# A change to a kernel

A Trainium2 kernel in Tile. Each change is traced through the code before it is run; then its result is given, and at the end why.

## The inputs

From the reference program:

~~~python
D_MODEL = 1024
BATCH = 1
SEQ = 2048
DEPTH = 1
CHUNK = 64
MIX_WIDTH = D_MODEL
HG_WIDTH = MIX_WIDTH // 2
HG_HEAD_DIM = 128
HG_HEADS = HG_WIDTH // HG_HEAD_DIM
S5_WIDTH = MIX_WIDTH - HG_WIDTH
S5_GROUP = 16
S5_GROUPS = S5_WIDTH // S5_GROUP
S5_STATE = 64
IN_WIDTH = 4 * HG_WIDTH + S5_WIDTH
D_FF = ((8 * D_MODEL // 3) + 127) // 128 * 128
CONV_WIDTH = 3
EPS = 1e-6
DT_MIN = 1e-3
DT_MAX = 1e-1
kernel_name = "hgrn2_s5_parallel_hybrid_block"
_drawn_inputs = setup_inputs
def setup_inputs(seed: int = 0) -> dict:
    key = jax.random.key(seed)
    ks = jax.random.split(key, 24)
    f32 = jnp.float32
    def nrm(k, shape, s):
        return jax.random.normal(k, shape, f32) * s
    def gain(k, shape):
        return 1.0 + 0.02 * jax.random.normal(k, shape, f32)
    a_im = jnp.broadcast_to(jnp.pi * jnp.arange(S5_STATE, dtype=f32), (DEPTH, S5_GROUPS, S5_STATE))
    return {
        "x": nrm(ks[0], (BATCH, SEQ, D_MODEL), 1.0),
        "in_norm_g": gain(ks[1], (DEPTH, D_MODEL)),
        "w_in": nrm(ks[2], (DEPTH, D_MODEL, IN_WIDTH), D_MODEL ** -0.5),
        "hg_lb": nrm(ks[3], (DEPTH + 1, HG_WIDTH), 0.1),
        "hg_norm_g": gain(ks[4], (DEPTH, HG_WIDTH)),
        "s5_a_re": -0.5 * jnp.exp(nrm(ks[5], (DEPTH, S5_GROUPS, S5_STATE), 0.02)),
        "s5_a_im": jnp.array(a_im),
        "s5_log_dt": jax.random.uniform(ks[6], (DEPTH, S5_GROUPS), f32, math.log(DT_MIN), math.log(DT_MAX)),
        "s5_b_re": nrm(ks[7], (DEPTH, S5_GROUPS, S5_STATE, S5_GROUP), (2 * S5_GROUP) ** -0.5),
        "s5_b_im": nrm(ks[8], (DEPTH, S5_GROUPS, S5_STATE, S5_GROUP), (2 * S5_GROUP) ** -0.5),
        "s5_c_re": nrm(ks[9], (DEPTH, S5_GROUPS, S5_GROUP, S5_STATE), S5_STATE ** -0.5),
        "s5_c_im": nrm(ks[10], (DEPTH, S5_GROUPS, S5_GROUP, S5_STATE), S5_STATE ** -0.5),
        "s5_d": nrm(ks[11], (DEPTH, S5_WIDTH), 1.0),
        "s5_w_glu": nrm(ks[12], (DEPTH, S5_WIDTH, S5_WIDTH), S5_WIDTH ** -0.5),
        "s5_b_glu": nrm(ks[13], (DEPTH, S5_WIDTH), 0.01),
        "w_out": nrm(ks[14], (DEPTH, MIX_WIDTH, D_MODEL), MIX_WIDTH ** -0.5),
        "ffn_norm_g": gain(ks[15], (DEPTH, D_MODEL)),
        "w_up": nrm(ks[16], (DEPTH, D_MODEL, 2 * D_FF), D_MODEL ** -0.5),
        "conv_w": nrm(ks[17], (DEPTH, CONV_WIDTH, 2 * D_FF), CONV_WIDTH ** -0.5),
        "conv_b": nrm(ks[18], (DEPTH, 2 * D_FF), 0.01),
        "w_down": nrm(ks[19], (DEPTH, D_FF, D_MODEL), D_FF ** -0.5),
        "final_norm_g": gain(ks[20], (D_MODEL,)),
    }
def setup_inputs(seed=0):
    import zlib
    import numpy as np
    out = dict(_drawn_inputs(seed))
    spreads = {}
    factors = {'in_norm_g': 2.828,
     'hg_norm_g': 6.844,
     's5_a_re': 8.0,
     's5_b_re': 3.457,
     's5_b_im': 3.448,
     's5_c_re': 3.442,
     's5_c_im': 3.46,
     's5_b_glu': 8.0,
     'ffn_norm_g': 4.178,
     'conv_b': 8.0,
     'final_norm_g': 2.953}
    for name, (base, spread) in spreads.items():
        noise = np.random.default_rng([zlib.crc32(name.encode()), seed]).standard_normal(out[name].shape)
        drawn = base * np.exp(spread * noise) if base else spread * noise
        out[name] = __import__('jax').numpy.asarray(drawn.astype(out[name].dtype))
    for name, factor in factors.items():
        out[name] = (out[name] * factor).astype(out[name].dtype)
    return out
~~~

## The kernel

This version passes the check below. Parts that the changes do not touch are left out, as marked.

~~~python
import math
from collections import defaultdict
from contextlib import ExitStack
import numpy as np
import concourse.bass as bass
from concourse import mybir
F32 = mybir.dt.float32
F32R = mybir.dt.float32r
I32 = mybir.dt.int32
AF = mybir.ActivationFunctionType
ALU = mybir.AluOpType
PSUM = bass.MemoryType.PSUM
DRAM = bass.MemoryType.DRAM
P = 128
SEQ = 2048
D = 1024
KT = D // P
HALF = 1024
BLK = 512
# ... lines 20 to 23 left out
NCH = HALF // TS
# ... lines 25 to 27 left out
C_HGG, C_LB0, C_LB1, C_BGL, C_FFG, C_ING = 0, 4, 8, 12, 16, 24
C_CW = 32
C_CB = C_CW + 3 * 44
NPAR = C_CB + 44
# ... lines 32 to 37 left out
def _body(ctx, tc, A, out, dbg=None):
    nc = tc.nc
    VE, SC, GP, PE = nc.vector, nc.scalar, nc.gpsimd, nc.tensor
    dma = nc.sync.dma_start
    def tt(eng, o, a, b, op):
        eng.tensor_tensor(o, a, b, op=op)
    def mul(o, a, b, eng=VE):
        eng.tensor_tensor(o, a, b, op=ALU.mult)
    def add(o, a, b, eng=VE):
        eng.tensor_tensor(o, a, b, op=ALU.add)
    def sub(o, a, b, eng=VE):
        eng.tensor_tensor(o, a, b, op=ALU.subtract)
    def ts(o, a, s1, op0, s2=None, op1=None, eng=VE):
        if op1 is None:
            eng.tensor_scalar(o, a, s1, None, op0=op0)
        else:
            eng.tensor_scalar(o, a, s1, s2, op0=op0, op1=op1)
    def stt(o, a, s, b, op0, op1, eng=VE):
        eng.scalar_tensor_tensor(o, a, s, b, op0=op0, op1=op1)
    dp = ctx.enter_context(tc.tile_pool(name="dram", bufs=1, space=DRAM))
    u_d = dp.tile([512, TS, 2 * NCH], F32, name="u_d")
    y_d = dp.tile([512, TS, 2 * NCH], F32, name="y_d")
    og_d = dp.tile([512, SEQ], F32, name="og_d")
# ... lines 61 to 66 stand in the diff
    sm = ctx.enter_context(tc.tile_pool(name="sm", bufs=2))
    xp = ctx.enter_context(tc.tile_pool(name="xp", bufs=4, side="right"))
    ident = cp.tile([P, P], F32, name="ident")
    mask = cp.tile([P, P], I32, name="mask")
    par = cp.tile([P, NPAR], F32, name="par")
    rst = cp.tile([P, SEQ // P], F32, name="rst")
    def x_tile(dt=F32):
        return xp.tile([P, D], dt, tag="x", name="xt")
    def rsqrt_mean(ss, n, width, tag, out=None, pool=None):
        pool = pool or sm
        v = pool.tile([P, n], F32, tag=tag + "v", name="rs_v")
        ts(v, ss, 1.0 / width, ALU.mult, EPS, ALU.add)
        yi = pool.tile([P, n], I32, tag=tag + "i", name="rs_i")
        ts(yi, v.bitcast(I32), 1, ALU.logical_shift_right)
        y = out if out is not None else pool.tile([P, n], F32, tag=tag + "y", name="rs_y")
        ts(y.bitcast(I32), yi, -1.0, ALU.mult, float(0x5F3759DF), ALU.add)
        t = pool.tile([P, n], F32, tag=tag + "t", name="rs_t")
        for _ in range(3):
            stt(t, y, -0.5, y, ALU.mult, ALU.mult)
            mul(t, t, v)
            stt(y, t, 1.5, y, ALU.add, ALU.mult)
# ... lines 88 to 103 stand in the diff
    def xn_tiles(pool, tb, tag):
        return [[pool.tile([P, 4, BLK], F32R, tag=f"{tag}{p}{tb}{kh}", name=f"{tag}{p}{tb}{kh}") for kh in range(2)]
                for p in "hl"]
    def first_tiles():
        return [[[fa.tile([P, BLK], F32R, tag=f"n{p}{kh}{q}", name=f"n{p}") for q in range(4)] for kh in range(2)]
                for p in "hl"]
    p2w = ExitStack()
    p2 = ctx.enter_context(ExitStack())
    ps_pj = p2.enter_context(tc.tile_pool(name="ps_pj", bufs=2, space=PSUM))
    ps_s5 = p2.enter_context(tc.tile_pool(name="ps_s5", bufs=2, space=PSUM))
    with ExitStack() as p1:
        p1l = ExitStack()
        xnp = p1l.enter_context(tc.tile_pool(name="xnp", bufs=1))
        cs = p1l.enter_context(tc.tile_pool(name="cs", bufs=1))
        wp = p1l.enter_context(tc.tile_pool(name="wp", bufs=2))
        sp = p1.enter_context(tc.tile_pool(name="sp", bufs=1, side="right"))
        hp = p1.enter_context(tc.tile_pool(name="hp", bufs=1, side="right"))
        ps_tr = p1.enter_context(tc.tile_pool(name="ps_tr", bufs=2, space=PSUM))
        ps_od = p1.enter_context(tc.tile_pool(name="ps_od", bufs=2, space=PSUM))
        def x_load(blk, tags=None):
            xs = []
            for j in range(4):
                src = A["xt"][blk, j]
                if tags is None:
                    xt = x_tile()
                    dma(xt, src)
                    xs += halves(xt)
                else:
                    for i in range(2):
                        xs.append(hp.tile([P, BLK], F32, tag=tags[j], name="xt_" + tags[j], bufs=2))
                        dma(xs[-1], src[:, i * BLK : (i + 1) * BLK])
            return xs
        def x_square(xs):
            acc = hp.tile([P, BLK], F32, tag="ks", name="xacc")
            for k in range(KT):
                sq = hp.tile([P, BLK], F32, tag=("vt", "kst")[k % 2], name="sq") if k else acc
                SC.activation(sq, xs[k], AF.Square)
# ... lines 141 to 143 left out
        def x_rstd(acc):
            ps = ps_tr.tile([P, 4], F32, tag="tr", name="ps_ss")
            for i in range(4):
                PE.matmul(ps[:, i : i + 1], acc[:, i * P : (i + 1) * P], ones, start=True, stop=True)
            return rsqrt_mean(ps, 4, D, "x")
        def x_spread(r, tb):
            VE.tensor_copy(rc[tb], r)
            ps = ps_tr.tile([P, 4, P], F32, tag="tr", name="ps_r")
            for i in range(4):
                PE.transpose(ps[:, i], r[:, i : i + 1].to_broadcast([P, P]), ident)
            SC.activation(rx[tb], ps.rearrange("p i t -> p (i t)"), AF.Copy)
        def x_split(xs, xn, k):
            g = par[:, C_ING + k : C_ING + k + 1]
            h = xn[0][k // 4][:, k % 4]
            SC.activation(h, xs[k], AF.Copy, scale=g)
            stt(xn[1][k // 4][:, k % 4], xs[k], g, h.bitcast(F32), ALU.mult, ALU.subtract)
        def load_w(cb, n=1, between=(), hf=0):
            wh = wp.tile([P, KT * P], F32R, tag="wh", name="wh")
            wl = wp.tile([P, KT * P], F32R, tag="wl", name="wl")
            if hf and cb >= 4:
# ... lines 164 to 166 left out
            raw = wp.tile([P, KT * P], F32, tag="wraw", name="wraw")
            for i in range(n):
                q = slice(i * D // n, (i + 1) * D // n)
                dma(raw[:, q], A["win"][cb].rearrange("p k c -> p (k c)")[:, q])
                split(raw[:, q], wh[:, q], wl[:, q], VE)
                if between:
                    between[i]()
            if cb >= 4:
                GP.dma_start(ws_d[cb - 4][:, 0], wh.bitcast(F32))
                GP.dma_start(ws_d[cb - 4][:, 1], wl.bitcast(F32))
            return wh, wl
        def project(w, xn, pool=ps_pj, tag="pj"):
            wh, wl = w
            ps = pool.tile([P, BLK], F32, tag=tag, name="ps_pj")
            for kt in range(KT):
# ... lines 182 to 184 left out
                PE.matmul(ps, a, xh, start=(kt == 0), stop=False)
                PE.matmul(ps, a, xl, start=False, stop=False)
                PE.matmul(ps, b, xh, start=False, stop=(kt == KT - 1))
            return ps
        def dve_exp(o, x, n, tag):
# ... lines 190 to 194 left out
            ts(k, k, magic, ALU.subtract)
            stt(xc, k, -0.693359375, xc, ALU.mult, ALU.add)
            stt(xc, k, 2.12194440e-4, xc, ALU.mult, ALU.add)
            p = cs.tile([P, n], F32, tag=tag + "c", name="ex_c", bufs=1)
            ts(p, xc, EXP_C[7], ALU.mult)
            for i in range(6, 0, -1):
                stt(p, p, EXP_C[i], xc, ALU.add, ALU.mult)
            ki = cs.tile([P, n], I32, tag=tag + "d", name="ex_d", bufs=1)
            ts(ki, k, 127.0, ALU.add, 8388608.0, ALU.mult)
            stt(o, p, 1.0, ki.bitcast(F32), ALU.add, ALU.mult)
        def dve_sincos(co, si, ph, n, tag):
# ... lines 206 to 210 left out
            ts(k, k, magic, ALU.subtract)
# ... lines 212 to 215 left out
            stt(r, k, -c1, ph, ALU.mult, ALU.add)
            stt(r, k, -c2, r, ALU.mult, ALU.add)
            stt(r, k, -c3, r, ALU.mult, ALU.add)
            mul(r2, r, r)
            ts(s, r2, 1.0 / 362880, ALU.mult)
            stt(s, s, -1.0 / 5040, r2, ALU.add, ALU.mult)
            stt(s, s, 1.0 / 120, r2, ALU.add, ALU.mult)
            stt(s, s, -1.0 / 6, r2, ALU.add, ALU.mult)
# ... lines 224 to 226 left out
            stt(c, c, 1.0 / 40320, r2, ALU.add, ALU.mult)
            stt(c, c, -1.0 / 720, r2, ALU.add, ALU.mult)
            stt(c, c, 1.0 / 24, r2, ALU.add, ALU.mult)
            stt(c, c, -0.5, r2, ALU.add, ALU.mult)
# ... lines 231 to 246 left out
            sub(a, a, b)
            mul(co, a, sg)
        def cmul(o_re, o_im, ar, ai, br, bi, tmp, eng=VE, neg_im=False):
            mul(o_re, ar, br, eng)
            mul(tmp, ai, bi, eng)
            sub(o_re, o_re, tmp, eng)
            mul(o_im, ar, bi, eng)
            mul(tmp, ai, br, eng)
            if neg_im:
                stt(o_im, o_im, -1.0, tmp, ALU.mult, ALU.subtract, eng)
            else:
                add(o_im, o_im, tmp, eng)
# ... lines 259 to 261 left out
        def lower_bound():
            l8 = cs.tile([P, 8], F32, tag="l8", name="l8", bufs=1)
            mx = cs.tile([P, 4], F32, tag="lmx", name="lmx", bufs=1)
            tt(VE, mx, par[:, C_LB0 : C_LB0 + 4], par[:, C_LB1 : C_LB1 + 4], ALU.max)
            sub(l8[:, 0:4], par[:, C_LB0 : C_LB0 + 4], mx)
            sub(l8[:, 4:8], par[:, C_LB1 : C_LB1 + 4], mx)
# ... lines 268 to 293 left out
        def s5_params():
# ... lines 295 to 309 left out
            GP.memset(pw[0][:, :, 0:1], 1.0)
            GP.memset(pw[1][:, :, 0:1], 0.0)
# ... lines 312 to 321 left out
            for s in range(8):
                GP.tensor_copy(pr[0][:, :, s], pw[0][:, :, 7 - s])
# ... lines 324 to 353 left out
            def renorm(c, s, w):
                t1 = big("z2", [P, n, w])
                t2 = big("zi", [P, n, w])
# ... lines 357 to 377 left out
        class S5:
# ... lines 379 to 406 left out
                ps = ps_s5.tile([P, BLK], F32, tag="s5", name="ps_wt")
# ... lines 408 to 413 left out
            def scan(self):
                p0 = self.p0
                b = ps_s5.tile([P, 2, 2, NCH], F32, tag="s5", name="ps_b")
# ... lines 417 to 425 left out
                t2 = sp.tile([P, 2, 2, NCH], F32, tag="z2", name="z2")
# ... lines 427 to 432 left out
                t3 = sp.tile([P, 2, 2, NCH + 1], F32, tag="z2", name="z3")
# ... lines 434 to 442 left out
                self.x = x = sp.tile([P, 2, 2, NCH], F32, tag="xs", name="xs")
# ... lines 444 to 472 left out
                    kp = ps_s5.tile([32, 2, P], F32, tag="s5", name="ps_k")
# ... lines 474 to 497 left out
                y = ps_s5.tile([P, 2, 2, NCH], F32, tag="s5", name="ps_y")
# ... lines 499 to 510 left out
        class Unit:
# ... lines 512 to 537 left out
                self.kt = kt = hp.tile([P, 4, 3, 64], F32, tag="kt", name="kt", bufs=2)
# ... lines 539 to 567 left out
            def flip(self, src, tag, bufs, scale=None):
                ps = ps_tr.tile([P, 4, P], F32, tag="tr", name="ps_" + tag)
                for i in range(4):
                    PE.transpose(ps[:, i], src[:, i], ident)
                dst = hp.tile([P, 4, P], F32, tag=tag, name=tag, bufs=bufs)
                if scale is None:
                    SC.activation(dst, ps, AF.Copy)
                else:
                    for i in range(4):
                        SC.activation(dst[:, i], ps[:, i], AF.Copy, scale=scale[:, i : i + 1])
                return dst
# ... lines 579 to 584 left out
                z = hp.tile([P, BLK], F32, tag="on", name="z")
# ... lines 586 to 588 left out
            def states(self):
# ... lines 590 to 592 left out
                self.st = st = hp.tile([P, 3, P], F32, tag="st", name="st")
# ... lines 594 to 597 left out
                for i in range(4):
                    dst = c if i == 3 else st[:, i]
# ... lines 600 to 604 left out
            def outputs(self):
# ... lines 606 to 613 left out
                ss = sm.tile([P, 4], F32, tag="oss", name="oss")
# ... lines 615 to 618 left out
                self.on = on = hp.tile([P, 4, P], F32, tag="on", name="on")
# ... lines 620 to 629 left out
        def y_gelu(b):
            ys = []
            for j in range(2):
# ... lines 633 to 638 left out
                SC.activation(w, y, AF.Square)
                ts(w, w, GA * 0.044715, ALU.mult, GA, ALU.add)
                mul(w, w, y)
                SC.activation(w, w, AF.Sigmoid)
                mul(y, y, w)
                ys.append(y)
            return ys
        todo = defaultdict(list)
        def at(slot, fn, *args):
            todo[slot].append((fn, args))
        for hf in range(2):
            for h in range(HEADS):
                s0 = 40 * hf + 8 + 8 * h
                for tb in range(2):
                    u = Unit(h, hf, tb)
                    todo["unit", hf, h, tb] = u
# ... lines 655 to 661 left out
            for bt in range(8):
                s0 = 40 * hf + 10 + (27 * bt + 6) // 8
                b = S5(hf, bt)
# ... lines 665 to 674 left out
        GP.memset(ones, 1.0)
        dma(par, A["par"])
        x0 = []
        xn = [xn_tiles(xnp, 0, "x"), None]
        def x_first(j):
            xt = x_tile()
            dma(xt, A["xt"][0, j])
            x0.extend(halves(xt))
# ... lines 683 to 686 left out
        dma(ident, A["ident"])
        acc = x_square(x0)
        dma(mask, A["mask"])
        for i in range(2):
            GP.memset(attms[i], 0.0)
        GP.memset(inj, 0.0)
        uorder = [(0, 0), (1, 0), (2, 0), (3, 0), (2, 1), (3, 1), (0, 1), (1, 1)]
        fetch = {0: 2, 1: 3, 4: 0, 5: 1, 6: 4, 38: 0, 39: 1}
        for hf in range(2):
            for n in range(40):
                slot = 40 * hf + n
                cb, tb = uorder[n] if n < 8 else (n // 2, n % 2)
                if slot == 39:
                    nxt = xn_tiles(xnp, 0, "x")
                    for k in range(KT):
                        x_split(x0, nxt, k)
                ps = project(W[cb], xn[tb], *((ps_s5, "s5") if slot in (2, 3) else ()))
                nf = fetch.get(n, n // 2 + 1 if n >= 8 and n % 2 == 0 else None)
                if nf is not None and slot < 78:
                    W[nf] = load_w(nf, 2 if slot < 2 else 1, hf=int(slot >= 38))
                if slot == 0:
                    x_spread(x_rstd(acc), 0)
                if n == 1:
                    if hf == 0:
                        x1 = x_load(1, ("k", "eb", "vn", "gs"))
                    xn[1] = xn_tiles(xnp, 1, "x")
                    for k in range(KT):
# ... lines 714 to 723 left out
                if slot == 39:
                    xn[0] = nxt
                    x1 = x_load(3)
                    x_spread(r1, 0)
                if cb < 4:
# ... lines 729 to 733 left out
                    c0 = hf * NCH + tb * 64
                    dma(u_d[cb * P : (cb + 1) * P, :, c0 : c0 + 64], t)
                else:
                    h, kind = (cb - 4) // 4, (cb - 4) % 4
                    u = todo["unit", hf, h, tb]
                    (u.gate, u.query, u.value, u.gatez)[kind](ps)
                for fn, args in todo.pop(slot, ()):
# ... lines 741 to 749 left out
                if slot == 77:
                    graw = []
                    for cb in range(4):
                        if cb % 2 == 0:
                            raw = x_tile()
                        graw.append(halves(raw)[cb % 2])
                        dma(graw[cb], A["wglu"][cb].rearrange("p k c -> p (k c)"))
                    oraw = {}
                    for kt in range(2):
                        raw = sp.tile([P, D], F32, tag="wt", name="oraw", bufs=2)
                        dma(raw, A["wout"][kt])
                        oraw[kt] = halves(raw)
                    for kt, tags in enumerate((("tw", "te"), ("zi", "z2"), ("z", "kr"), ("ug", "mt"), ("tv", "tv"), ("k", "k")), 2):
# ... lines 763 to 769 left out
        for cb in range(4):
            split(graw[cb], wg[0][cb], wg[1][cb], VE)
        def y_split(y):
            gp = [wop.tile([P, 4, BLK], F32R, tag=f"g{p}", name=f"g{p}") for p in range(2)]
            for kt in range(4):
                split(y[kt // 2][:, (kt % 2) * BLK : (kt % 2 + 1) * BLK], gp[0][:, kt], gp[1][:, kt], VE)
            return gp
        def glu_mm(gp, cb, pool, tag):
            ps = pool.tile([P, BLK], F32, tag=tag, name="ps_glu")
            for kt in range(4):
                a = wg[0][cb][:, kt * P : (kt + 1) * P]
                PE.matmul(ps, a, gp[0][:, kt], start=(kt == 0), stop=False)
                PE.matmul(ps, a, gp[1][:, kt], start=False, stop=False)
                PE.matmul(ps, wg[1][cb][:, kt * P : (kt + 1) * P], gp[0][:, kt], start=False, stop=(kt == 3))
            return ps
        def split_out(kt, raws, eng):
            for j in range(2):
                q = slice(j * BLK, (j + 1) * BLK)
                split(raws[j], wo[0][kt][:, q], wo[1][kt][:, q], eng)
        g0 = y_split(y0)
        wo = [[None] * KT, [None] * KT]
        for kt in (2, 3, 4, 5, 0, 1, 6, 7):
            for p in range(2):
                wo[p][kt] = wop.tile([P, D], F32R, name=f"wo{p}{kt}")
        for kt in range(4):
            split_out(kt, oraw[kt], VE)
        pglu = []
        for n, slot in enumerate(sorted(k for k in todo if not isinstance(k, tuple))):
            for fn, args in todo[slot]:
                fn(*args)
            pglu.append(glu_mm(g0, n, *((ps_pj, "pj") if n < 2 else (ps_s5, "s5"))))
            if n == 1:
                for kt in range(4, KT):
                    split_out(kt, oraw[kt], VE)
        while len(pglu) < 4:
            n = len(pglu)
            pglu.append(glu_mm(g0, n, *((ps_pj, "pj") if n < 2 else (ps_s5, "s5"))))
# ... lines 807 to 813 left out
    mx = p2.enter_context(tc.tile_pool(name="mx", reuse_waits="tile", bufs=2, side="right"))
    p2.enter_context(p2w)
    ps_o = p2.enter_context(tc.tile_pool(name="ps_o", reuse_waits="tile", bufs=4, space=PSUM))
    def og_parts(b):
        parts = [[], []]
        for h in range(HEADS):
            if h % 2 == 0:
                og = x_tile()
            oq = og[:, (h % 2) * BLK : (h % 2 + 1) * BLK]
            dma(oq, og_d[h * P : (h + 1) * P, b * BLK : (b + 1) * BLK])
            for p in range(2):
                parts[p].append(mx.tile([P, BLK], F32R, tag=f"m{p}{h}", name="ogp", bufs=1))
            split(oq, parts[0][h], parts[1][h], VE if b == 0 and h < 2 else GP)
        return parts
    def glu_out(y, cb, ps, parts):
        z = mx.tile([P, BLK], F32, tag="junk" if cb % 2 else "z", name="z", bufs=1)
        SC.activation(z, ps, AF.Sigmoid, bias=par[:, C_BGL + cb : C_BGL + cb + 1])
# ... lines 831 to 834 left out
        SC.activation(hv, zv, AF.Copy)
        sub(zp[1].rearrange("p (c s) -> p c s", s=TS), zv, hv.bitcast(F32))
        for p in range(2):
            parts[p].append(zp[p])
    def out_tile(b, i, parts, ss, weave=(), then=None):
        weave = list(weave)
        t0 = b * BLK + i * P
        xt = mx.tile([P, D], F32, tag="x2", name="x2")
        dma(xt, A["x"][t0 : t0 + P, :])
        tq = slice(i * P, (i + 1) * P)
        pss = [ps_o.tile([P, BLK], F32, tag="o", name="ps_out") for _ in range(2)]
        for kt in range(KT):
            for lp, rp, first, last in ((0, 0, kt == 0, False), (0, 1, False, False), (1, 0, False, kt == KT - 1)):
                for nh in range(2):
                    PE.matmul(pss[nh], parts[lp][kt][:, tq], wo[rp][kt][:, nh * BLK : (nh + 1) * BLK],
                              start=first, stop=last)
            if weave and kt % 2:
                weave.pop(0)()
        if then:
            then()
        for nh in range(2):
            q = slice(nh * BLK, (nh + 1) * BLK)
            add(xt[:, q], xt[:, q], pss[nh])
# ... lines 858 to 876 stand in the diff
            h = pool.tile([P, BLK], F32R, tag="wh", name="uh", bufs=8)
            l = pool.tile([P, BLK], F32R, tag="wl", name="ul", bufs=8)
            split(s, h, l, eng)
# ... lines 880 to 892 stand in the diff
        }
        return made, [ops[k] for k in MAKE]
    def raw_up(f):
        raws = []
        for j in range(2):
            raw = W3["pool"].tile([P, D], F32, tag="raw", name="uraw", bufs=3)
            dma(raw, A["wup"][2 * f + j].rearrange("p k c -> p (k c)"))
            raws.append(halves(raw))
        return raws
    def first_up():
# ... lines 903 to 916 stand in the diff
        if b < 3:
            parts[b + 1] = [[], []]
        else:
            W3["raw"] = []
            for j in range(4):
# ... lines 922 to 930 stand in the diff
                if i == 0:
                    y = y_gelu(b + 1)
# ... lines 933 to 946 stand in the diff
        p3w.close()
        return
    with ExitStack() as p3:
        pa = p3.enter_context(ExitStack())
        pa.enter_context(p3w)
        fb = pa.enter_context(tc.tile_pool(name="fb", reuse_waits="tile", bufs=1))
        fx = pa.enter_context(tc.tile_pool(name="fx", reuse_waits="tile", bufs=6, side="right"))
        ps_c = pa.enter_context(tc.tile_pool(name="ps_c", reuse_waits="tile", bufs=2, space=PSUM))
# ... lines 955 to 1000 stand in the diff
        def product(ps, w, t, fresh, weave=()):
            weave = list(weave)
            for kt in range(4):
                a = w[0][:, kt * P : (kt + 1) * P]
                b = w[1][:, kt * P : (kt + 1) * P]
                for l, r, first, end in ((a, t[0], kt == 0, False), (a, t[1], False, False), (b, t[0], False, kt == 3)):
                    PE.matmul(ps, l, r[kt], start=(fresh and first), stop=end, skip_group_check=not fresh)
                if weave:
                    weave.pop(0)()
        def conv(hf, cb, cin):
            if hf == 0:
                GP.memset(cin[:, 0:2], 0.0)
                GP.tensor_copy(halo[:, cb], cin[:, HALF : HALF + 2])
            else:
                GP.tensor_copy(cin[:, 0:2], halo[:, cb])
            c = wide()[:, 0:HALF]
            tap = [par[:, C_CW + 44 * j + cb : C_CW + 44 * j + cb + 1] for j in range(3)]
            SC.activation(c, cin[:, 2 : HALF + 2], AF.Identity, scale=tap[2], bias=par[:, C_CB + cb : C_CB + cb + 1])
            stt(c, cin[:, 1 : HALF + 1], tap[1], c, ALU.mult, ALU.add)
            stt(c, cin[:, 0:HALF], tap[0], c, ALU.mult, ALU.add)
            return c
        def unit(hf, f, w, tok, order, after, weave):
            bank = {k: ps_c.tile([P, BLK], F32, tag=k, name="ps_" + k) for k in ("u", "v", "w")}
            cg, cv = wide(), wide()
            lo, hi = slice(2, BLK + 2), slice(BLK + 2, HALF + 2)
            u, v, p2_ = bank["u"], bank["v"], bank["w"]
            done = {
                "P1": lambda: SC.activation(cg[:, lo], u, AF.Copy),
                "P5": lambda: SC.activation(cv[:, hi], v, AF.Copy),
                "P6": lambda: SC.activation(cg[:, hi], u, AF.Copy),
                "P2": lambda: add(cg[:, lo], cg[:, lo], p2_),
                "P7": lambda: add(cv[:, hi], cv[:, hi], u),
                "P3": lambda: add(cg[:, hi], cg[:, hi], v),
                "P4": lambda: SC.activation(cv[:, lo], u, AF.Copy),
            }
            home = {"P1": u, "P6": u, "P7": u, "P4": u, "P5": v, "P3": v, "P2": p2_}
            seen, gate = set(), None
            for k in order:
                product(home[k], w[k], tok[FACTOR[k]], k in ("P1", "P5", "P2"), weave.get(k, ()))
                done[k]()
                seen.add(k)
                if gate is None and {"P1", "P2", "P3", "P5", "P6"} <= seen:
                    gate = conv(hf, 2 * f, cg)
                    SC.activation(gate, gate, AF.Silu)
                if after:
                    after.pop(0)()
            val = conv(hf, 2 * f + 1, cv)
            mul(val, gate, val)
            (GP.dma_start if hf and f == NF - 1 else dma)(gv_d[f, :, hf * HALF : (hf + 1) * HALF], val)
# ... lines 1050 to 1058 stand in the diff
                last = f == NF - 1
                if not (hf and last):
                    raws = raw_up((f + 1) % NF)
                    w_next, ops = unit_weights(*raws)
# ... lines 1063 to 1082 stand in the diff
        fd = p3.enter_context(tc.tile_pool(name="fd", reuse_waits="tile", bufs=1))
        ps_d = p3.enter_context(tc.tile_pool(name="ps_d", reuse_waits="tile", bufs=1, space=PSUM))
        accs = []
        def load_acc(c):
            for m in range(2):
                t0 = (4 * c + 2 * m) * P
                dma(accs[c][m], h_d[t0 : t0 + 2 * P, :].rearrange("(i p) d -> p i d", p=P))
        def acc_of(t):
            return accs[t // 4][t % 4 // 2][:, t % 2]
        for n in range(8, NW):
            for p in "hl":
                fd.tile([P, BLK], F32R, tag=f"d{p}{n}", name="d" + p)
        fd.tile([P, 2, BLK // 2], F32R, tag="gh", name="gvh", bufs=NV)
        for c in range(4):
            accs.append([fd.tile([P, 2, D], F32, tag=f"acc{c}{m}", name="accp") for m in range(2)])
        fd.tile([P, 2, BLK], F32, tag="gr", name="graw", bufs=2)
        fd.tile([P, 2, BLK // 2], F32R, tag="gl", name="gvl", bufs=NV)
        slots = {"w": 0}
        def w_pair():
            n = slots["w"] % NW
            slots["w"] += 1
            if n < 8:
                return [fa.tile([P, BLK], F32R, tag=f"n{p}{n // 4}{n % 4}", name="d" + p) for p in "hl"]
            return [fd.tile([P, BLK], F32R, tag=f"d{p}{n}", name="d" + p) for p in "hl"]
        def v_pair():
            return [fd.tile([P, 2, BLK // 2], F32R, tag="g" + p, name="gv" + p, bufs=NV) for p in "hl"]
        def down_weights(fs):
            made, raw, src = {}, [], {}
            def load():
                for f in fs:
                    raw.append(halves(x_tile()))
                    dma(raw[-1][0], A["wdown"][f][:, 0:BLK])
                    dma(raw[-1][1], A["wdown"][f][:, BLK:D])
            def sums():
                (b11, b12), (b21, b22) = raw
                t1, t2, t4 = (fd.tile([P, BLK], F32, tag="ws", name="ws", bufs=6) for _ in range(3))
                sub(t1, b12, b11, GP)
                sub(t2, b22, t1, GP)
                sub(b12, b22, b12, GP)
                sub(t4, b21, t2, GP)
                src.update(P1=b11, P2=b21, P3=b22, P4=t4, P5=t1, P6=t2, P7=b12)
            def put(k):
                made[k] = w_pair()
                split(src[k], *made[k], VE)
            return made, load, sums, put
        def gated_tokens(pairs, c, eng):
            made, raw, tmp = {}, [], {}
            H2 = BLK // 2
            def load():
                for odd in range(2):
                    r = fd.tile([P, 2, BLK], F32, tag="gr", name="graw", bufs=2)
                    for j in range(2):
                        dma(r[:, j], gv_d[2 + 2 * pairs[j] + odd, :, c * BLK : (c + 1) * BLK])
                    raw.append((r[:, :, 0:H2], r[:, :, H2:BLK]))
            def put(k, t, eng):
                made[k] = v_pair()
                split(t, *made[k], eng)
            def summed(k, a, b, op):
                tmp[k] = fd.tile([P, 2, H2], F32, tag="gs", name="gs", bufs=3)
                tt(eng, tmp[k], a, b, op)
                put(k, tmp[k], VE)
            ops = {
                "P1": lambda: put("P1", raw[0][0], VE),
                "P5": lambda: summed("P5", raw[0][1], raw[1][1], ALU.add),
                "P6": lambda: summed("P6", tmp["P5"], raw[0][0], ALU.subtract),
                "P2": lambda: put("P2", raw[1][0], VE),
                "P7": lambda: summed("P7", raw[0][0], raw[0][1], ALU.subtract),
                "P3": lambda: summed("P3", raw[1][0], tmp["P6"], ALU.subtract),
                "P4": lambda: put("P4", raw[1][1], VE),
            }
            return made, load, ops
        HOME = {"P1": "u", "P6": "u", "P7": "u", "P4": "u", "P5": "v", "P3": "v", "P2": "w"}
        TO = {"P1": (0, 0), "P6": (0, 1), "P7": (1, 1), "P4": (1, 0), "P5": (1, 1), "P3": (0, 1), "P2": (0, 0)}
        def banks():
            return {k: ps_d.tile([P, 2, BLK], F32, tag=k, name="ps_d" + k, bufs=n) for k, n in (("u", 2), ("v", 1), ("w", 1))}
        def one_product(k, ps, i, wds, gv):
            fresh = k in ("P1", "P5", "P2")
            gh, gl = gv[k]
            n = 0
            for j in range(2):
                wh, wl = wds[j][k]
                for l, r in ((gh, wh), (gh, wl), (gl, wh)):
                    PE.matmul(ps[:, i], l[:, j, i * P : (i + 1) * P], r, start=(fresh and n == 0), stop=(n == 5),
# ... lines 1166 to 1178 left out
        def last_chunk(c, wds, gv):
            bank = banks()
            order = [(k, 0) for k in ("P1", "P2", "P5", "P6", "P3", "P7")] + [("P1", 1), ("P4", 0)]
            order += [(k, 1) for k in ("P2", "P5", "P6", "P3", "P7", "P4")]
            for k, i in order:
# ... lines 1184 to 1189 left out
                if k == "P3":
                    squares(4 * c + i, last=i == 1)
                elif k == "P4" or (k == "P7" and i == 1):
                    squares(4 * c + 2 + i, None if i == 0 else nh, last=True)
        at = {"tiles": [], "ss": None}
        late = []
        def squares(t, half=None, last=False):
            if at["ss"] is None:
                at["ss"] = sf.tile([P, 2, 4], F32, tag="fss", name="fss")
            n, ss, a = len(at["tiles"]), at["ss"], acc_of(t)
            junk = x_tile()
            if half is None:
                SC.activation(junk, a, AF.Square, accum_out=ss[:, 0, n : n + 1])
            else:
                q = slice(half * BLK, (half + 1) * BLK)
                SC.activation(junk[:, q], a[:, q], AF.Square, accum_out=ss[:, half, n : n + 1])
                if half:
                    return
                add(ss[:, 0, n : n + 1], ss[:, 0, n : n + 1], ss[:, 1, n : n + 1])
            at["tiles"].append(t)
            if last:
                late.append((at["tiles"], ss))
                at["tiles"], at["ss"] = [], None
        def scale(tiles, ss, split_last=False):
            n, r = len(tiles), []
            def one(j, t):
                a = acc_of(t)
                o = out[t * P : (t + 1) * P, :]
                if split_last and j == n - 1:
                    for k in range(2):
                        q = slice(k * BLK, (k + 1) * BLK)
                        stt(a[:, q], a[:, q], r[0][:, j : j + 1], fing[:, q], ALU.mult, ALU.mult)
                        dma(o[:, q], a[:, q])
                elif n == 4 and j % 2:
                    SC.activation(a, a, AF.Copy, scale=r[0][:, j : j + 1])
                    mul(a, a, fing, GP)
                    dma(o, a)
                else:
                    stt(a, a, r[0][:, j : j + 1], fing, ALU.mult, ALU.mult)
                    dma(o, a)
            return [lambda: r.append(rsqrt_mean(ss[:, 0, 0:n], n, D, f"f{n}", pool=sf))] + [
                (lambda j=j, t=t: one(j, t)) for j, t in enumerate(tiles)]
        def down(t, gv, wd):
# ... lines 1233 to 1236 left out
            for n, (j, lp, rp) in enumerate(terms):
                for nh in range(2):
                    PE.matmul(ps[:, nh], gv[j][lp][:, tq], wd[j][nh][rp], start=(n == 0), stop=(n == 5))
            add(acc, acc, ps.rearrange("p n d -> p (n d)"))
        def plain_weights():
            ws = []
            for f in range(2):
                raw = x_tile()
                dma(raw, A["wdown"][f])
                ws.append([])
                for q in halves(raw):
                    ws[-1].append(w_pair())
                    split(q, *ws[-1][-1], VE)
            return ws
        def plain_tokens(c):
            raw = x_tile().rearrange("p (f t) -> p f t", f=2) if c < 2 else fd.tile(
# ... lines 1253 to 1255 left out
            def ready():
                gs = []
                for f in range(2):
                    pair = [t.rearrange("p j t -> p (j t)") for t in v_pair()]
                    split(raw[:, f], *pair, VE)
                    gs.append(pair)
# ... lines 1262 to 1264 left out
        first = [0, 0] + [2 * (n // 4 + 1) for n in range(16)] + [0, 0]
        second = [2 * (n // 4) + 1 for n in range(NS)]
        steps = list(zip(first, second))
# ... lines 1268 to 1279 left out
        gsets = [gated_tokens(p, n % 4, VE if n == 0 else GP) for n, p in enumerate(steps)]
# ... lines 1281 to 1283 left out
        for c in range(4):
            for i in range(4):
                down(4 * c + i, first_g[c], first_w)
                if i == 0:
                    if c < 3:
                        first_g[c + 1] = first_g[c + 1]()
                    if c < 2:
# ... lines 1291 to 1293 left out
                        first_g.append(plain_tokens(c + 2))
# ... lines 1295 to 1305 left out
        coming = None
        for n in range(NS):
# ... lines 1308 to 1313 left out
            if n + 2 in comes or n + 1 in comes:
                if n + 2 in comes:
                    coming = weights_of(steps[n + 2][comes[n + 2]], n + 2)
# ... lines 1317 to 1345 left out
def _layout(inp):
# ... lines 1347 to 1352 left out
    order = [16, 17, 18, 19]
# ... lines 1354 to 1401 left out
~~~

## The check

Each version is built for the chip and then run in the instruction-level simulator with its race detector on. The run must end, and the outputs must be finite and agree with the reference within bounds. A version can fail by a data race, a semaphore race, a deadlock, NaN or inf, wrong values, a read of memory that it has not written, or a refusal by the build. The simulator fills memory that was never written with NaN and refuses most reads of bytes that still belong to an earlier tile. Tile gives a tile its slot at its first write; tiles of one tag take their slots in the order in which the code first writes them, while other ready work may be reordered; a deadlock over slots is found when the kernel is built. The race detector takes semaphore waits and drains, with what follows from them, as order. Queue order serves between TensorE's matmuls and transposes, except in the row-tile case below; on another engine it does not order a compute instruction's write after an earlier compute instruction's read, whatever the distance. It also counts as data races, when nothing orders them, two engines on one PSUM bank and 32-partition quadrant, reads included; two matmuls from different row tiles of one tiling mode into one bank and quadrant; and two Pool instructions in which different Q7 cores both read or both write the same 16 partitions, the cores being counted from each operand's start partition. A wait on an engine's compute instruction covers its earlier compute instructions. Most reads of SBUF or PSUM bytes last written under another tensor's name are refused, padding included.

## Change 1, to the kernel above

~~~diff
--- before.py
+++ after.py
@@ -61,6 +61,8 @@
     h_d = dp.tile([SEQ, D], F32, name="h_d")
     gv_d = dp.tile([NF, P, SEQ], F32, name="gv_d")
     ws_d = [dp.tile([P, 2, KT * P], F32, name=f"ws_d{i}") for i in range(16)]
+    tr_d = [{k: dp.tile([P, 4, BLK], F32, name=f"tr_{k}{hf}") for k in ("B11", "B21", "T1", "T2", "B22", "T3", "T4")}
+            for hf in range(2)]
     m_d = dp.tile([8, 32 * 8 * (MS - 16) + MS], F32, name="m_d")
     tb_d = dp.tile([8, 4, P, 512], F32, name="tb_d")
     cp = ctx.enter_context(tc.tile_pool(name="cp", bufs=1))
@@ -88,16 +90,6 @@
         return y
     def halves(t):
         return [t[:, 0:BLK], t[:, BLK:D]]
-    def block_flips(xs, gcol, dst, pool, tag):
-        def one(kt):
-            ps = pool.tile([P, BLK], F32, tag=tag, name="ps_x")
-            for i in range(4):
-                PE.transpose(ps[:, i * P : (i + 1) * P], xs[i][kt // 4][:, (kt % 4) * P : (kt % 4 + 1) * P], ident)
-            g = par[:, gcol + kt : gcol + kt + 1]
-            h = dst[0][kt // 4][kt % 4]
-            SC.activation(h, ps, AF.Copy, scale=g)
-            stt(dst[1][kt // 4][kt % 4], ps, g, h.bitcast(F32), ALU.mult, ALU.subtract)
-        return [(lambda kt=kt: one(kt)) for kt in range(KT)]
     def split(raw, h, l, eng=GP):
         SC.activation(h, raw, AF.Copy)
         sub(l, raw, h.bitcast(F32), eng)
@@ -858,19 +850,51 @@
             junk = mx.tile([P, BLK], F32, tag="junk", name="junk2", bufs=1)
             SC.activation(junk, xt[:, q], AF.Square, accum_out=ss[:, nh, i : i + 1])
         dma(h_d[t0 : t0 + P, :], xt)
-    def h_load(blk):
-        hs = []
-        for i in range(4):
-            t = 4 * blk + i
-            ht = x_tile()
-            dma(ht, h_d[t * P : (t + 1) * P, :])
-            SC.activation(ht, ht, AF.Copy, scale=rst[:, t : t + 1])
-            hs.append(halves(ht))
-        return hs
+    def token_rows(hf, q, pool, tag, first=None):
+        x, b = [], []
+        def load():
+            for j in range(2):
+                xt = x_tile().rearrange("p (i k c) -> p i k c", i=4, k=2)
+                for i in range(4):
+                    t = 8 * hf + 4 * j + i
+                    dma(xt[:, i], h_d[t * P : (t + 1) * P, :].rearrange("p (k q c) -> p k q c", k=2, q=4)[:, :, q])
+                    SC.activation(xt[:, i], xt[:, i], AF.Copy, scale=rst[:, t : t + 1])
+                x.append(xt)
+        def turned(j):
+            b.append(halves(x_tile()))
+            for k in range(2):
+                ps = pool.tile([P, BLK], F32, tag=tag, name="ps_x")
+                for i in range(4):
+                    PE.transpose(ps[:, i * P : (i + 1) * P], x[j][:, i, k], ident)
+                g = par[:, C_FFG + q + 4 * k : C_FFG + q + 4 * k + 1]
+                SC.activation(b[j][k], ps, AF.Copy, scale=g)
+        def sums():
+            (b11, b21), (b12, b22) = b
+            t1, t2 = halves(x_tile())
+            t3, t4 = halves(x_tile())
+            sub(t1, b12, b11)
+            sub(t2, b22, t1)
+            sub(t4, b21, t2)
+            sub(t3, b22, b12)
+            for k, t in dict(T1=t1, T2=t2, B22=b22, T3=t3, T4=t4).items():
+                dma(tr_d[hf][k][:, q], t)
+            for k, t in enumerate((b11, b21)):
+                if first:
+                    split(t, first[0][k][q], first[1][k][q], VE)
+                else:
+                    dma(tr_d[hf][("B11", "B21")[k]][:, q], t)
+        return [load, lambda: turned(0), lambda: turned(1), sums]
+    def token_load(hf, k):
+        rows = []
+        for p in range(2):
+            xt = x_tile()
+            dma(xt.rearrange("p (q t) -> p q t", q=2), tr_d[hf][k][:, 2 * p : 2 * p + 2])
+            rows += halves(xt)
+        return rows
     p3w = ExitStack()
     W3 = {}
     MAKE = ("P1", "P5", "P6", "P2", "P7", "P3", "P4")
-    def unit_weights(g, v):
+    def unit_weights(g, v, eng_s=GP):
         pool = W3["pool"]
         made, tmp = {}, {}
         def put(k, s, eng):
@@ -880,13 +904,13 @@
             made[k] = (h, l)
         def summed(k, a, b, op, eng):
             s = tmp[k] = pool.tile([P, BLK], F32, tag="st", name="us", bufs=3)
-            tt(GP, s, a, b, op)
+            tt(eng_s, s, a, b, op)
             put(k, s, eng)
         ops = {
             "P1": lambda: put("P1", g[0], VE),
-            "P5": lambda: summed("P5", v[0], v[1], ALU.add, GP),
+            "P5": lambda: summed("P5", v[0], v[1], ALU.add, eng_s),
             "P6": lambda: summed("P6", tmp["P5"], g[0], ALU.subtract, VE),
-            "P2": lambda: put("P2", g[1], GP),
+            "P2": lambda: put("P2", g[1], eng_s),
             "P7": lambda: summed("P7", g[0], v[0], ALU.subtract, VE),
             "P3": lambda: summed("P3", g[1], tmp["P6"], ALU.subtract, VE),
             "P4": lambda: put("P4", v[1], VE),
@@ -903,14 +927,14 @@
         p2w.close()
         W3["pool"] = p3w.enter_context(tc.tile_pool(name="fw", reuse_waits="tile", bufs=2))
         r = W3["raw"]
-        W3["w"], ops = unit_weights(r[0:2], r[2:4])
+        W3["w"], ops = unit_weights(r[0:2], r[2:4], VE)
         for op in ops:
             op()
     parts = [None] * 4
     parts[0] = og_parts(0)
     for cb in range(4):
         glu_out(y0, cb, pglu[cb], parts[0])
-    hn = [None, None]
+    hn = None
     for b in range(4):
         ss = sm.tile([P, 2, 4], F32, tag="hss", name="hss")
         weave = ()
@@ -922,9 +946,16 @@
                 raw = mx.tile([P, BLK], F32, tag=f"z{j % 2}{j // 2}", name="uraw")
                 dma(raw, A["wup"][j // 2].rearrange("p k c -> p (k c)")[:, (j % 2) * BLK : (j % 2 + 1) * BLK])
                 W3["raw"].append(raw)
-            hs = h_load(0)
-            hn[0] = first_tiles()
-            weave = block_flips(hs, C_FFG, hn[0], ps_s5, "s5")
+            hn = first_tiles()
+            rows = [token_rows(0, q, ps_s5, "s5", hn) for q in range(4)]
+            rows[0][0]()
+            weave = []
+            for q in range(4):
+                weave += [rows[q][1], rows[q][2]]
+                if q < 3:
+                    weave.append(lambda q=q: (rows[q + 1][0](), rows[q][3]()))
+                else:
+                    weave.append(rows[q][3])
         for i in range(4):
             out_tile(b, i, parts[b], ss, weave[4 * i : 4 * i + 4], first_up if (b, i) == (3, 3) else None)
             if b < 3:
@@ -933,14 +964,15 @@
                     gp = y_split(y)
                 for cb in ((), (0,), (1,), (2, 3))[i]:
                     glu_out(y, cb, glu_mm(gp, cb, ps_pj, "pj"), parts[b + 1])
-            elif i == 1:
-                hs = h_load(1)
         if b < 3:
             o = og_parts(b + 1)
             for p in range(2):
                 parts[b + 1][p] = o[p] + parts[b + 1][p]
         add(ss[:, 0], ss[:, 0], ss[:, 1])
-        rsqrt_mean(ss[:, 0], 4, D, "h", out=rst[:, 4 * b : 4 * b + 4])
+        rms = lambda b=b, ss=ss: rsqrt_mean(ss[:, 0], 4, D, "h", out=rst[:, 4 * b : 4 * b + 4])
+        if b < 3:
+            rms()
+    ahead = {k: token_load(0, k) for k in ("T1", "T2")}
     p2.close()
     if dbg == 2:
         dma(out["h"], h_d)
@@ -955,46 +987,12 @@
         halo = fx.tile([P, 44, 2], F32, name="halo", bufs=1)
         def wide():
             return fx.tile([P, HALF + 2], F32, tag="cv", name="cv")
-        def flip(xs, kt):
-            ps = ps_c.tile([P, BLK], F32, tag="x", name="ps_x")
-            for i in range(4):
-                PE.transpose(ps[:, i * P : (i + 1) * P], xs[i][kt // 4][:, (kt % 4) * P : (kt % 4 + 1) * P], ident)
-            return ps
-        def token_sums(xs, first, tok):
-            tok.update({k: [[t[:, q] for q in range(4)] for t in
-                            (fb.tile([P, 4, BLK], F32R, tag=f"{k}{p}", name=f"t{k}{p}") for p in "hl")]
-                        for k in ("T1", "T2", "T3", "T4", "B22")})
-            b = {}
-            def gained(q, j):
-                if j == 0:
-                    b[q] = wide()
-                kt = q + 4 * j
-                SC.activation(b[q][:, j * BLK : (j + 1) * BLK], flip(xs, kt), AF.Copy,
-                              scale=par[:, C_FFG + kt : C_FFG + kt + 1])
-            def part(k, q, s, eng):
-                split(s, tok[k][0][q], tok[k][1][q], eng)
-            def sums(q):
-                b12, b22 = b[q][:, 0:BLK], b[q][:, BLK:D]
-                h11, l11 = (first[p][0][q].bitcast(F32) for p in range(2))
-                h21, l21 = (first[p][1][q].bitcast(F32) for p in range(2))
-                t12, t34 = wide(), wide()
-                t1, t2, t3, t4 = t12[:, 0:BLK], t12[:, BLK:D], t34[:, 0:BLK], t34[:, BLK:D]
-                sub(t1, b12, h11)
-                sub(t1, t1, l11)
-                part("T1", q, t1, VE)
-                sub(t3, b22, b12, GP)
-                sub(t2, b22, t1)
-                part("T2", q, t2, VE)
-                part("B22", q, b22, GP)
-                part("T3", q, t3, GP)
-                sub(t4, h21, t2)
-                add(t4, t4, l21)
-                part("T4", q, t4, VE)
-            def one(q, j):
-                gained(q, j)
-                if j:
-                    sums(q)
-            return [(lambda q=q, j=j: one(q, j)) for q in range(4) for j in range(2)]
+        def token_split(rows, k, dst):
+            if k not in dst:
+                t = [fb.tile([P, 4, BLK], F32R, tag=f"{k}{p}", name=f"t{k}{p}") for p in "hl"]
+                dst[k] = [[t[p][:, q] for q in range(4)] for p in range(2)]
+            for q in range(4):
+                split(rows[q], dst[k][0][q], dst[k][1][q], VE)
         FACTOR = {"P1": "B11", "P2": "B21", "P3": "B22", "P4": "T4", "P5": "T1", "P6": "T2", "P7": "T3"}
         NORMAL = ("P1", "P5", "P6", "P2", "P7", "P3", "P4")
         EDGE = ("P1", "P2", "P5", "P6", "P3", "P7", "P4")
@@ -1050,9 +1048,23 @@
         def first_block(tok, first):
             tok["B11"] = [first[p][0] for p in range(2)]
             tok["B21"] = [first[p][1] for p in range(2)]
+        def coming(hf, dst, order):
+            got = {}
+            def one(n):
+                if n:
+                    token_split(got.pop(order[n - 1]), order[n - 1], dst)
+                if n < len(order):
+                    got[order[n]] = token_load(hf, order[n])
+            return [(lambda n=n: one(n)) for n in range(len(order) + 1)]
+        for k in ("T1", "T2", "B22", "T3", "T4"):
+            for p in "hl":
+                fb.tile([P, 4, BLK], F32R, tag=f"{k}{p}", name=f"t{k}{p}")
         tok = {}
-        first_block(tok, hn[0])
-        sums = token_sums(hs, hn[0], tok)
+        first_block(tok, hn)
+        for k in ("T1", "T2"):
+            token_split(ahead[k], k, tok)
+        rest = coming(0, tok, ("B22", "T3", "T4"))
+        rows = [token_rows(1, q, ps_c, "x") for q in range(4)]
         w = W3["w"]
         for hf in range(2):
             for f in range(NF):
@@ -1063,20 +1075,26 @@
                 else:
                     w_next, ops = None, []
                 weave = {}
-                if f == 0:
-                    weave = {"P1": sums[0:4], "P2": sums[4:8]}
+                if f == 0 and hf == 0:
+                    weave = {k: [op] for k, op in zip(("P1", "P2", "P5", "P6"), rest)}
+                elif f == 0:
+                    weave = {"P1": [rest[5]], "P2": [rest[6]], "P5": [rest[7]]}
                 elif last and hf == 0:
-                    hs = h_load(2)
-                    nxt = first_tiles()
-                    fl = block_flips(hs, C_FFG, nxt, ps_c, "x")
-                    weave = {"P5": fl[0:2], "P6": fl[2:4], "P3": fl[4:6], "P7": fl[6:8]}
+                    nxt = {}
+                    first_block(nxt, first_tiles())
+                    rest = coming(1, nxt, ("B11", "B21", "T1", "T2", "B22", "T3", "T4"))
+                    rest[0]()
+                    weave = {k: [op] for k, op in zip(("P5", "P6", "P7", "P4"), rest[1:5])}
+                elif hf == 0 and f % 4 == 2 and f < 18:
+                    weave = {"P4": [rows[f // 4][0]]}
+                elif hf == 0 and f % 4 == 3 and f < 19:
+                    weave = {"P1": [rows[f // 4][1]], "P5": [rows[f // 4][2]], "P6": [rows[f // 4][3]]}
                 unit(hf, f, w, tok, EDGE if f == 0 or last else NORMAL, ops, weave)
                 w = w_next
+                if (hf, f) == (0, 0):
+                    rms()
                 if last and hf == 0:
-                    hs = h_load(3)
-                    tok = {}
-                    first_block(tok, nxt)
-                    sums = token_sums(hs, nxt, tok)
+                    tok = nxt
         pa.close()
         NW, NV = 16, 8
         sf = p3.enter_context(tc.tile_pool(name="sf", bufs=2))
~~~

### Trace

1. The hunks in order.
- DRAM: adds `tr_d`, two dicts of seven `[P, 4, BLK]` F32 tiles.
- Removes `block_flips` (its transposes and splits).
- Replaces `h_load` with `token_rows(hf, q, pool, tag, first)` and adds `token_load`. Both use `x_tile()`, pool `xp`, tag "x"; `token_rows` also uses a PSUM pool passed in.
- `unit_weights` gains `eng_s`; `first_up` passes VE.
- `hn` becomes one set. At b == 3 the weave has 12 operations on `ps_s5`, tag "s5", plus `xp`.
- The `h_load(1)` at i == 1 goes.
- `rms` is deferred for b == 3; `ahead` loads T1 and T2 before `p2.close()`.
- `flip` and `token_sums` go; `token_split` writes the `fb` tags.
- `coming`, the `fb` tile() calls, and `rows` for half 1 on `ps_c` tag "x".
- The weave schedule of the `f`/`hf` loop, `rms()` after (0, 0), and `tok = nxt`.

2. `tr_d` shapes. The write is `dma(tr_d[hf][k][:, q], t)`, [P, 512] into [P, 512]. The read is `tr_d[hf][k][:, 2 * p : 2 * p + 2]`, [P, 2, 512], into `xt.rearrange("p (q t) -> p q t", q=2)`, also [P, 2, 512]. Rows q = 0..3 are all written for B22, T1..T4. B11 and B21 are written only when `first` is falsy, that is for half 1, and read only by `coming(1, ...)`. No unwritten DRAM read appears here.

3. Indices in `token_rows`. The tile view is i=4, k=2, c=128: 1024 elements. The source column is 512k + 128q + c, so the block is kt = q + 4k, and the gain column is `C_FFG + q + 4 * k`. For q=0 that is blocks 0 and 4; q=3 gives 3 and 7. `b[j][k]` holds token block j, feature half k, so `(b11, b21), (b12, b22) = b` matches the old use: `h11` from feature half 0, `b12` and `b22` from token block 1. The sums agree: T1 = b12-b11, T2 = b22-T1, T4 = b21-T2, T3 = b22-b12. Values are sound.

4. Does `rst` exist when it is read? Half 0 reads t = 0..7, written by the rms of b=0 and b=1, called at once since b < 3. Half 1 reads t = 8..15; columns 12..15 come from the deferred `rms()` after unit (0, 0), and the first `rows[0][0]` runs at f=2. The lambda binds `b=b, ss=ss`. Writer precedes reader in code order.

5. Slots of `xp`, tag "x". `xp` has `bufs=4`, and `x_tile()` passes no other count. The weave at b == 3 is, in code order: load(q0) beforehand; turned0(q0); turned1(q0); then `(rows[q + 1][0](), rows[q][3]())`, that is load(q1), then sums(q0); then turned0(q1), turned1(q1), and so on.
First writes of the tag:
 - X0, X1 (load q0): two slots.
 - B0 (turned 0), B1 (turned 1): slots three and four.
 - X0', X1' (load q1): take the slots of X0 and X1 once their transposes have read them.
 - T12 (`t1, t2`), T34 (`t3, t4`) from sums(q0).
 - B0' (turned0 of q1), B1'.
When T12 is due, the holders are X0', X1', B0 and B1. Four of four.

6. Can one of the four be released before T12? B0 is read by `sub(t1, b12, b11)`, by `sub(t4, b21, t2)` and by the splits of b11 and b21. B1 is read by t1, t2, t3 and the B22 DMA. Both therefore outlive the first write of T12, and of T34 too, because t4 and t3 are halves of T34. X0' is read by the transposes of turned0(q1), which stand later in the code but are ready work that may move ahead. The question is whether that movement is enough.

7. Movement examined. turned0(q1) takes one PSUM tile of `ps_s5` per k. `ps_s5` has `bufs=2`, and pglu's two earlier "s5" tiles are drained by `glu_out(y0, ...)`. Suppose both k tiles of turned0(q1) get banks: eight transposes read X0' fully, and X0' can release. T12 then takes that slot. T34 is next: holders are X1', B0, B1 and T12.
 - T12 is read by `sub(t4, b21, t2)`, whose output is in T34, so it stays.
 - B0 and B1 stay by step 6.
 - X1' needs the transposes of turned1(q1), which need an "s5" bank. Both banks hold the results of turned0(q1), and each is emptied only by `SC.activation(b[j][k], ps, AF.Copy, scale=g)` into B0'.
 - B0' has its first write after T34 in the order of the tag, so it cannot take a slot earlier.
The ring is T34 -> X1' -> an "s5" bank -> the copy into B0' -> T34. No member can move first, even with the most favourable reordering. Without that reordering, the ring closes at T12 already.

8. Could the allocation order differ? X0' and X1' are first written by the DMAs of `rows[q + 1][0]()`, called before `rows[q][3]()` in the lambda. The order is fixed at X0', X1', T12, T34. At q=1 and q=2 the pattern would repeat; at q=3 only `rows[3][3]` stands, with no load before it, which would fit. Other "x" users near by (`og_parts`) finish their splits earlier and give no extra slot.

9. Remaining places, briefly. Half 1's `rows` never load ahead: load at f%4 == 2, then turned, turned, sums at f%4 == 3, so X0 and X1 are free before T12. `ahead` takes 2 + 2 tiles, and the loads of `rest` follow the splits. `coming(1)` at the last f of half 0 splits B11 at P5 and B21 at P6, after P1 and P2; T1 at P7 after P5; T2 at P4 after P6. `EDGE` is P1, P2, P5, P6, P3, P7, P4, so the old factors are done. `eng_s=VE` works on SBUF only, legal. The bare `fb.tile` calls write nothing.

10. Weighing. Data, indices and `rst` order hold up. The four-slot tag "x" cannot carry two prefetched tiles, two turned tiles and two sum tiles at q=0, and the two "s5" banks give no way out. This holds on every schedule, so a deadlock over slots is expected when the kernel is built, before any value is compared.

Verdict before the run: it deadlocks (chance of passing: 4 in 100).

### Result

The version deadlocked.

~~~text
DeadlockException: Deadlock detected!
Tile xt_7863 (needed by I-7867, InstTensorTensor from kernel.py::49) is waiting for a slot of tag 'x' of pool 'xp' (bufs=4); all of that tag's slots are held by xt_7794, xt_7819, xt_7853, xt_7862.
Tile ps_x_7926 (needed by I-7927, InstMatmult from kernel.py::868) is waiting for a slot of tag 's5' of pool 'ps_s5' (bufs=2); all of that tag's slots are held by ps_x_7890, ps_x_7896.
Tile uraw_8535 (needed by I-8536, InstDMACopy from kernel.py::923) is waiting for a slot of tag 'raw' of pool 'fw' (bufs=3); all of that tag's slots are held by uraw_8325, uraw_8327, uraw_8533.
Tile us_8487 (needed by I-8488, InstTensorTensor from kernel.py::43) is waiting for a slot of tag 'st' of pool 'fw' (bufs=3); all of that tag's slots are held by us_8382, us_8415, us_8468.
Tile uh_8384 (needed by I-8386, InstActivation from kernel.py::94) is waiting for a slot of tag 'wh' of pool 'fw' (bufs=8); all of that tag's slots are held by uh_8229, uh_8235, uh_8241, uh_8245, uh_8251, uh_8257, uh_8261, uh_8351.
If the tiles on a line above must be live at the same time, raise bufs= for their tag or give some of them another tag.
  line 1415, in kernel: with _tile.TileContext(nc) as tc:
~~~

## Trying a fix

Steps 5 to 7 found it. xt_7863 is T34; xt_7794 and xt_7819 are B0 and B1, xt_7853 is X1', xt_7862 is T12. ps_x_7926 is the bank of turned1(q1), behind ps_x_7890 and ps_x_7896. The waits in `fw` follow. Sums must precede the next load.

~~~diff
--- before.py
+++ after.py
@@ -954,5 +954,5 @@
                 weave += [rows[q][1], rows[q][2]]
                 if q < 3:
-                    weave.append(lambda q=q: (rows[q + 1][0](), rows[q][3]()))
+                    weave.append(lambda q=q: (rows[q][3](), rows[q + 1][0]()))
                 else:
                     weave.append(rows[q][3])
~~~

With the sums first, T12 and T34 take the slots of X0 and X1, whose transposes precede them. The next loads then wait only for readers of B0 and B1, all of which have their tiles. Half 1 already runs in this order. No tile or byte is added, and the weave stays at 12 operations. The risk left is a fault behind the deadlock, in the `tr_d` round trip, the late `rms` or the `fb` slots; all three read soundly. Chance of passing: 84 in 100.

The patched version passed the check.

The run confirms that the patched version builds and passes; it was not run on a chip. The patch cures the fault for the check and gives up only the load of the next rows ahead of the current sums. The forecast's "Sums must precede the next load" is stricter than the rule: the message also names more slots or another tag for some of the tiles, where SBUF has the room. No printed line needs the same mending. The forecast says the next loads "wait only for readers of B0 and B1"; T12 and T34 hold slots too, and whichever tiles are released first serve.

## Why change 1 failed

The rule comes from the check: tiles of one tag get their slots in the code order of their first writes, so a prefetch written ahead of the sums is served ahead of them. Before the change, `h_load(0)` filled the four slots, `block_flips` wrote no tile of that tag, and `h_load(1)` stood after the last of the eight flips.

On a chip. The build stops while the instructions are being ordered, so no program exists and nothing reaches a chip.

The trace in hindsight. Step 7 decided it, on top of steps 5 and 6: it followed the most favourable reordering to T34 instead of stopping at T12, and the message shows that state. The result settles the question that step 6 left open. Step 8's remark that other "x" users "finish their splits earlier" may lean partly on left-out lines, such as those of `y_gelu`. The patched version settles that nothing in steps 2, 3, 4 and 9 fails the check.

To carry over. When a change prefetches into a tag that the current step still allocates from, list that tag's first writes in code order and count the live holders at each one. Follow also the PSUM banks that must drain before a holder can be released.
